# Hybrid recurrent and retention layer with output projection and final normalization

A Trainium2 kernel in Tile, and a series of changes to it. Each change is traced through the code, then its result is given.

The first loop makes two passes `ph` over nine token tiles: TensorE projects split high and low halves of the input, and the vector and scalar engines run the convolution, the gates and the scan, four channel blocks per pass, storing results in `ydram`. The second loop makes two passes over 32 chunks of 128 tokens and computes four retention heads per pass with a running `state`. `sweep` then multiplies `ydram` by `w_out` with seven block products per unit, in two halves `h`; the first half accumulates into `hdram[n]`, which holds the residual rows, and the second adds that and normalizes. Weights and operands share the 28 slots of `big`, staging loads share the six slots of `raws`, and matmuls write the tags a to d of `psp`. Tracked tile accesses generate the semaphores, and `tc.issue_after` adds ordering edges on one engine.

## The inputs

The reference program's inputs, by name, type and shape:

~~~text
x: float32 [1, 4096, 1024]
meta_tokens: float32 [16, 1024]
norm_gain: float32 [1, 1024]
w_in: float32 [1, 1024, 5120]
conv_w: float32 [1, 4, 1024]
conv_b: float32 [1, 1024]
w_rg: float32 [1, 8, 128, 128]
b_rg: float32 [1, 1024]
w_ig: float32 [1, 8, 128, 128]
b_ig: float32 [1, 1024]
lru_lambda: float32 [1, 1024]
ret_norm_gain: float32 [1, 1024]
w_out: float32 [1, 2048, 1024]
final_norm_gain: float32 [1024]
~~~

## The kernel

This version passes the check below.

~~~python
import math
from contextlib import ExitStack
import numpy as np
import concourse.bass as bass
import concourse.tile as tile
from concourse import mybir
from concourse._compat import with_exitstack
F32 = mybir.dt.float32
F32R = mybir.dt.float32r
AF = mybir.ActivationFunctionType
ALU = mybir.AluOpType
PSUM = bass.MemoryType.PSUM
DRAM = bass.MemoryType.DRAM
P = 128
D = 1024
KT = D // P
SEQ = 4096
NM = 16
NT = SEQ // P
HEADS = 8
QK = 64
VD = 128
EPS = 1e-6
LW = 1024
TB = 512
NBIG = 28
@with_exitstack
def hybrid_kernel(ctx: ExitStack, tc: tile.TileContext, xa, x, meta, w_in, w_out,
                  w_rg, w_ig, vecs, fgain, trig, trigm, mask, dec, ident, out):
    nc = tc.nc
    store = nc.sync
    cpool = ctx.enter_context(tc.tile_pool(name="const", bufs=1))
    big = ctx.enter_context(tc.tile_pool(name="big", bufs=NBIG))
    raws = ctx.enter_context(tc.tile_pool(name="raws", bufs=6))
    dpool = ctx.enter_context(tc.tile_pool(name="dpool", bufs=1, space=DRAM))
    psp = ctx.enter_context(tc.tile_pool(name="psp", bufs=2, space=PSUM))
    acd = ctx.enter_context(ExitStack())
    mp = acd.enter_context(tc.tile_pool(name="mp", bufs=2))
    ydram = [dpool.tile([P, 16, P], F32, name=f"ydram{n}") for n in range(NT)]
    def const(shape, name, src=None, dtype=F32):
        t = cpool.tile(shape, dtype, name=name)
        if src is not None:
            nc.sync.dma_start(out=t, in_=src)
        return t
    vec = const([P, 10, 8], "vec", vecs)
    gain = vec[:, 0, :]
    pm_half = const([P, 8], "pm_half")
    nc.vector.memset(pm_half, -0.5)
    rstd = const([P, NT + 1], "rstd")
    ssum = const([P, NT + 1], "ssum")
    state = const([P, 2, VD], "state")
    es = const([P, NT, 2], "es")
    er = const([P, NT], "er")
    carry = const([P, 4], "carry")
    hist = const([P, 4, 3], "hist")
    hb = const([P, 2, 8], "hb")
    wsc = const([P, 16], "wsc")
    c4 = const([P, 8], "c4")
    cm2 = const([P, 8], "cm2")
    def rsqrt_mean(dst, src, np_, cols, scale):
        nc.gpsimd.tensor_scalar(dst, src, scale, EPS, op0=ALU.mult, op1=ALU.add)
        nc.gpsimd.tensor_tensor(dst, dst, pm_half[:np_, :cols], op=ALU.pow)
    def channel_constants():
        nc.vector.tensor_scalar(hb, vec[:, 2:4, :], 0.5, None, op0=ALU.mult)
        nc.vector.memset(wsc[:, 0:8], 0.5)
        nc.vector.tensor_scalar(wsc[:, 8:16], vec[:, 5, :], 0.5, None, op0=ALU.mult)
        lam = vec[:, 4, :]
        tmp = {}
        for nm in ("ee", "nabs", "z", "zp", "w", "w2", "acc", "ml", "sp"):
            tmp[nm] = const([P, 8], "lam_" + nm)
        ee, nabs, z, zp, w, w2, acc, ml, sp = tmp.values()
        nc.vector.memset(ee, math.e)
        nc.scalar.activation(nabs, lam, AF.Abs)
        nc.vector.tensor_scalar(nabs, nabs, -1.0, None, op0=ALU.mult)
        nc.gpsimd.tensor_tensor(z, ee, nabs, op=ALU.pow)
        nc.vector.tensor_scalar(zp, z, 2.0, None, op0=ALU.add)
        nc.vector.reciprocal(zp, zp)
        nc.vector.tensor_tensor(w, z, zp, op=ALU.mult)
        nc.vector.tensor_tensor(w2, w, w, op=ALU.mult)
        nc.vector.memset(acc, 1.0 / 19.0)
        for n in range(17, 0, -2):
            nc.vector.tensor_tensor(acc, acc, w2, op=ALU.mult)
            nc.vector.tensor_scalar(acc, acc, 1.0 / n, None, op0=ALU.add)
        nc.vector.tensor_tensor(acc, acc, w, op=ALU.mult)
        nc.vector.tensor_scalar(ml, lam, -1.0, 0.0, op0=ALU.mult, op1=ALU.max)
        nc.vector.scalar_tensor_tensor(sp, acc, 2.0, ml, op0=ALU.mult, op1=ALU.add)
        nc.vector.tensor_scalar(c4, sp, 2.0, None, op0=ALU.mult)
        nc.vector.tensor_scalar(cm2, sp, -4.0, None, op0=ALU.mult)
    def split(src, hi, lo, scale=None):
        if scale is None:
            nc.scalar.activation(hi, src, AF.Identity)
            return nc.vector.tensor_tensor(lo, src, hi.bitcast(F32), op=ALU.subtract)
        else:
            nc.scalar.activation(hi, src, AF.Identity, scale=scale)
            nc.vector.scalar_tensor_tensor(lo, src, scale, hi.bitcast(F32),
                                           op0=ALU.mult, op1=ALU.subtract)
    def mm3(ps, a, b, start, stop):
        (ah, al), (bh, bl) = a, b
        nc.tensor.matmul(ps, ah, bh, start=start, stop=False)
        nc.tensor.matmul(ps, ah, bl, start=False, stop=False)
        nc.tensor.matmul(ps, al, bh, start=False, stop=stop)
    w_lru = w_in.rearrange("(k p) c -> p k c", p=P)
    idf = None
    def lru_weight(ph, b, kind, fast):
        c0 = kind * LW + (4 * ph + b) * P
        raw = raws.tile([P, KT, P], F32, tag="raw", name="lraw")
        nc.sync.dma_start(out=raw, in_=w_lru[:, :, c0:c0 + P])
        hi = big.tile([P, KT, P], F32R, tag="b", name="lwh")
        lo = big.tile([P, KT, P], F32R, tag="b", name="lwl")
        if fast:
            for k in range(KT):
                split(raw[:, k], hi[:, k], lo[:, k], scale=gain[:, k:k + 1])
        else:
            nc.gpsimd.tensor_tensor(raw, raw, gain.unsqueeze(2).to_broadcast([P, KT, P]), op=ALU.mult)
            split(raw, hi, lo)
        return hi, lo
    def gate_weight(ph):
        raw = raws.tile([P, 2, 4, P], F32, tag="raw", name="graw")
        nc.sync.dma_start(out=raw[:, 0], in_=w_rg[4 * ph:4 * ph + 4].rearrange("h i j -> i h j"))
        nc.sync.dma_start(out=raw[:, 1], in_=w_ig[4 * ph:4 * ph + 4].rearrange("h i j -> i h j"))
        hi = big.tile([P, 2, 4, P], F32R, tag="b", name="gwh")
        lo = big.tile([P, 2, 4, P], F32R, tag="b", name="gwl")
        split(raw, hi, lo)
        return hi, lo
    rws, rxs = {}, {}
    def ret_w(ph, kind, k2):
        if (ph, kind, k2) not in rws:
            raw = raws.tile([P, 2, 512], F32, tag="raw", name="cwraw")
            if kind == 0:
                for s in range(2):
                    c0 = 2048 + 512 * s + 256 * ph
                    nc.sync.dma_start(out=raw[:, :, s * 256:(s + 1) * 256],
                                      in_=w_lru[:, 2 * k2:2 * k2 + 2, c0:c0 + 256])
            else:
                c0 = 2048 + 1024 * kind + 512 * ph
                nc.sync.dma_start(out=raw, in_=w_lru[:, 2 * k2:2 * k2 + 2, c0:c0 + 512])
            hi = big.tile([P, 2, 512], F32R, tag="b", name="cwh")
            lo = big.tile([P, 2, 512], F32R, tag="b", name="cwl")
            for k in range(2):
                split(raw[:, k], hi[:, k], lo[:, k], scale=gain[:, 2 * k2 + k:2 * k2 + k + 1])
            rws[ph, kind, k2] = (hi, lo)
        return rws[ph, kind, k2]
    def ret_x(ph, n):
        if (ph, n) not in rxs:
            if n < 0:
                raw = raws.tile([P, KT, NM], F32, tag="raw", name="mraw")
                nc.sync.dma_start(out=raw, in_=xa[:, :, 0:NM])
                xm = big.tile([P, KT, P], F32R, tag="b", name="xm")
                nc.gpsimd.memset(xm.bitcast(F32), 0.0)
                split(raw, xm[:, :, 0:NM], xm[:, :, 32:32 + NM])
                rxs[ph, n] = xm
            else:
                i = next(j for j, tt in enumerate(ttiles) if n in tt[2])
                o = (n - ttiles[i][2][0]) * P + (NM if i == 0 else 0)
                parts = []
                for s, nm in enumerate(("xhi", "xlo")):
                    t = big.tile([P, KT, P], F32R, tag="b", name=nm)
                    nc.sync.dma_start(out=t.bitcast(F32), in_=xsd[i][s][:, :, o:o + P])
                    parts.append(t)
                rxs[ph, n] = tuple(parts)
        return rxs[ph, n]
    wst = [[[dpool.tile([P, 2, 512], F32, name=f"wst{h}_{i}_{g}") for g in range(2)] for i in range(8)]
           for h in range(2)]
    hdram = [dpool.tile([P, D], F32, name=f"hdram{n}") for n in range(NT)]
    def stage_w(h, k):
        r = []
        for kk in (k, k + 4):
            t = raws.tile([P, 2, 512], F32, tag="raw", name="sraw")
            r0 = (8 * h + kk) * P
            nc.sync.dma_start(out=t, in_=w_out[r0:r0 + P, :].rearrange("p (c d) -> p c d", c=2))
            nc.scalar.activation(t, t, AF.Identity, scale=wsc[:, 8 * h + kk:8 * h + kk + 1])
            r.append(t)
        (b11, b12), (b21, b22) = [(t[:, 0], t[:, 1]) for t in r]
        def put(i, src):
            store.dma_start(out=wst[h][i][k // 2][:, k % 2, :], in_=src)
        put(1, b11)
        put(2, b21)
        put(3, b22)
        nc.vector.tensor_tensor(b11, b12, b11, op=ALU.subtract)
        put(5, b11)
        nc.vector.tensor_tensor(b12, b22, b12, op=ALU.subtract)
        put(7, b12)
        nc.vector.tensor_tensor(b22, b22, b11, op=ALU.subtract)
        put(6, b22)
        nc.vector.tensor_tensor(b21, b21, b22, op=ALU.subtract)
        put(4, b21)
    wo = {}
    xwp = osp = gb = None
    chain = []
    def load(out_, in_):
        with ExitStack() as st:
            if chain:
                st.enter_context(tc.issue_after(chain.pop().ins))
            chain.append(nc.sync.dma_start(out=out_, in_=in_))
    ORDER = ((1, 0), (6, 1), (7, 2), (5, 3), (2, 0), (4, 2), (3, 3))
    def out_w(h, i, g):
        if (h, i, g) not in wo:
            raw = raws.tile([P, 2, 512], F32, tag="raw", name="oraw")
            load(raw, wst[h][i][g])
            pool = xwp if i in (3, 4) or (i, g) == (2, 1) else big
            hi = pool.tile([P, 2, 512], F32R, tag="b", name="owh")
            lo = pool.tile([P, 2, 512], F32R, tag="b", name="owl")
            split(raw, hi, lo)
            wo[h, i, g] = (hi, lo)
        return wo[h, i, g]
    class Unit:
        def __init__(self, h, n0, n1):
            self.h, self.n, self.y, self.raw = h, (n0, n1), {}, None
        def load(self):
            self.raw = []
            for n in self.n:
                t = raws.tile([P, 2, 4, P], F32, tag="raw", name="yraw")
                load(t, ydram[n][:, 8 * self.h:8 * self.h + 8, :].rearrange("p (g k) t -> p g k t", g=2))
                self.raw.append(t)
        def operand(self, i):
            if self.raw is None:
                self.load()
            (a11, a12), (a21, a22) = [(t[:, 0], t[:, 1]) for t in self.raw]
            if i == 6:
                if osp is None:
                    self.s1 = mp.tile([P, 4, P], F32, tag="mm", name="s1", bufs=4)
                else:
                    self.s1 = osp.tile([P, 4, P], F32, name="s1")
                nc.vector.tensor_tensor(self.s1, a21, a22, op=ALU.add)
                nc.vector.tensor_tensor(a21, a11, a21, op=ALU.subtract)
                nc.vector.tensor_tensor(a11, self.s1, a11, op=ALU.subtract)
            elif i == 3:
                nc.vector.tensor_tensor(a12, a12, a11, op=ALU.subtract)
            src = {1: a11, 6: a11, 7: a21, 5: getattr(self, "s1", None), 2: a12, 4: a22, 3: a12}[i]
            t = big.tile([P, 2, 4, P], F32R, tag="b", name="yop")
            self.y[i] = t
            return split(src, t[:, 0], t[:, 1])
    def residual(u):
        u.r = []
        for n in u.n:
            t = raws.tile([P, D], F32, tag="raw", name="xres")
            load(t, hdram[n])
            u.r.append(t)
    def late_unit(u):
        return u.h == 1 and u.n[1] == NT - 1
    def product(u, i, b):
        if i == 1:
            u.g = [psp.tile([P, 512], F32, tag=t, name=f"o{t}") for t in "abcd"]
        if i == 7:
            u.x = [osp.tile([P, D], F32, name=f"h{j}") for j in range(2)]
            if late_unit(u):
                residual(u)
        yt, ps = u.y[i], u.g[b]
        more = i in (2, 3, 4)
        for k in range(4):
            hi, lo = out_w(u.h, i, k // 2)
            ah, al = yt[:, 0, k, :], yt[:, 1, k, :]
            bh, bl = hi[:, k % 2], lo[:, k % 2]
            nc.tensor.matmul(ps, ah, bh, start=k == 0 and not more, stop=False, skip_group_check=more)
            nc.tensor.matmul(ps, ah, bl, start=False, stop=False, skip_group_check=more)
            mm = nc.tensor.matmul(ps, al, bh, start=False, stop=k == 3, skip_group_check=more)
        return mm
    def combine(u, i):
        g = u.g
        if i == 1:
            u.u = osp.tile([P, 512], F32, name="u2")
            nc.scalar.copy(out=u.u, in_=g[0])
            return
        if i == 6:
            return nc.vector.tensor_tensor(u.u, u.u, g[1], op=ALU.add)
        x0, x1 = u.x
        if i == 7:
            return nc.vector.tensor_tensor(x1[:, 512:], u.u, g[2], op=ALU.add)
        add = lambda o, p, q: nc.vector.tensor_tensor(o, p, q, op=ALU.add)
        if i == 5:
            return add(x1[:, 512:], x1[:, 512:], g[3])
        if late_unit(u):
            r0, r1 = u.r
            if i == 2:
                add(r0[:, 512:], r0[:, 512:], u.u)
                add(r1[:, :512], r1[:, :512], u.u)
                add(x1[:, 512:], r1[:, 512:], x1[:, 512:])
                return add(x0[:, :512], r0[:, :512], g[0])
            if i == 4:
                op = add(x1[:, :512], r1[:, :512], g[2])
                finished(u, 1, g[2])
            else:
                op = add(x0[:, 512:], r0[:, 512:], g[3])
                finished(u, 0, g[3])
            return op
        if i == 2:
            return nc.scalar.copy(out=x0[:, :512], in_=g[0])
        if i == 4:
            op = add(x1[:, :512], u.u, g[2])
            finished(u, 1, g[2])
        else:
            op = add(x0[:, 512:], u.u, g[3])
            finished(u, 0, g[3])
        return op
    ending = []
    def finished(u, j, sq):
        t, n = u.x[j], u.n[j]
        if u.h == 0:
            nc.gpsimd.dma_start(out=hdram[n], in_=t, accum_op=ALU.add)
            return
        if not late_unit(u):
            nc.gpsimd.dma_start(out=t, in_=hdram[n], accum_op=ALU.add)
        for c in range(2):
            nc.scalar.activation(sq, t[:, 512 * c:512 * c + 512], AF.Square, accum_out=es[:, n, c:c + 1])
        nc.gpsimd.tensor_scalar(er[:, n:n + 1], es[:, n, 0:1], es[:, n, 1:2], D * EPS,
                                op0=ALU.add, op1=ALU.add)
        nc.gpsimd.tensor_tensor(er[:, n:n + 1], er[:, n:n + 1], pm_half[:, 0:1], op=ALU.pow)
        ending.append((t, n))
    def end(keep=0):
        while len(ending) > keep:
            t, n = ending.pop(0)
            nc.vector.scalar_tensor_tensor(t, t, er[:, n:n + 1], gb, op0=ALU.mult, op1=ALU.mult)
            nc.gpsimd.dma_start(out=out[n * P:(n + 1) * P, :], in_=t)
    steps = []
    for h in range(2):
        for grp in [(0, 2)] + [(2 * v,) for v in range(2, 16)]:
            us = [Unit(h, n, n + 1) for n in grp]
            steps += [(u, i, b) for i, b in ORDER for u in us]
    def sweep():
        ready = 0
        for s, (u, i, b) in enumerate(steps):
            while ready < (8 if s < 4 else min(len(steps), max(10, s + 9))):
                v, j, _ = steps[ready]
                if j not in v.y:
                    sp = v.operand(j)
                ready += 1
            if s == 4:
                for j, _ in ORDER:
                    for g in range(2):
                        out_w(0, j, g)
            mm = product(u, i, b)
            if s == 3:
                yield mm, sp
                for v, j, _ in steps[:3]:
                    combine(v, j)
            if s >= 3:
                op = combine(u, i)
            if i == 5 or (i, u.n[0]) == (6, 4):
                with tc.issue_after(op.ins):
                    end(2 if i == 6 else 0)
            if u.h == 0 and u.n[1] == NT - 1:
                for g in range(2):
                    out_w(1, i, g)
        end()
    bounds = [0, NM + 2 * P] + [NM + 4 * P + TB * i for i in range(8)]
    ttiles = []
    for i in range(len(bounds) - 1):
        lo_, hi_ = bounds[i], bounds[i + 1]
        ttiles.append((lo_, hi_ - lo_, list(range(max(0, (lo_ - NM) // P), (hi_ - NM) // P))))
    xsd = [[dpool.tile([P, KT, tt[1]], F32, name=f"xs{i}_{s}") for s in range(2)]
           for i, tt in enumerate(ttiles)]
    rrow = [dpool.tile([1, TB], F32, name=f"rrow{i}") for i in range(len(ttiles))]
    with ExitStack() as ab:
        tp = ab.enter_context(tc.tile_pool(name="ab_t", bufs=1))
        def stats_tile(n):
            xn = raws.tile([P, D], F32, tag="raw", name="xn")
            if n < 0:
                nc.sync.dma_start(out=xn[:NM], in_=meta)
                nc.scalar.activation(xn[:NM], xn[:NM], AF.Square, accum_out=ssum[:NM, NT:NT + 1])
                rsqrt_mean(rstd[:NM, NT:NT + 1], ssum[:NM, NT:NT + 1], NM, 1, 1.0 / D)
                nc.gpsimd.tensor_copy(out=rstd[32:32 + NM, NT:NT + 1], in_=rstd[:NM, NT:NT + 1])
            else:
                nc.sync.dma_start(out=xn, in_=x[n * P:(n + 1) * P, :])
                nc.scalar.activation(xn, xn, AF.Square, accum_out=ssum[:, n:n + 1])
                rsqrt_mean(rstd[:, n:n + 1], ssum[:, n:n + 1], P, 1, 1.0 / D)
        def stats(i):
            t0, T, tiles = ttiles[i]
            if i == 0:
                stats_tile(-1)
            for n in tiles:
                stats_tile(n)
            if i > 0:
                store.dma_start(out=rrow[i][0, :T].rearrange("(n p) -> p n", p=P),
                                in_=rstd[:, tiles[0]:tiles[-1] + 1])
        def load_rb(ph, i):
            t0, T, tiles = ttiles[i]
            rb = mp.tile([P, TB], F32, tag="rb", name="rb", bufs=2)
            if ph == 0 and i == 0:
                pr = psp.tile([P, TB], F32, tag="c", name="pr")
                nc.tensor.matmul(pr[:, 0:NM], rstd[:NM, NT:NT + 1].to_broadcast([NM, P]), idf[:NM, :NM],
                                 start=True, stop=True)
                for j, n in enumerate(tiles):
                    nc.tensor.matmul(pr[:, NM + j * P:NM + (j + 1) * P],
                                     rstd[:, n:n + 1].to_broadcast([P, P]), idf, start=True, stop=True)
                nc.vector.tensor_copy(out=rb[:, :T], in_=pr[:, :T])
                store.dma_start(out=rrow[i][:, :T], in_=rb[0:1, :T])
            else:
                nc.sync.dma_start(out=rb[:, :T],
                                  in_=rrow[i][:, :T].partition_broadcast(P).rearrange("a b c -> a (b c)"))
            return rb
        def load_x(ph, i, k2):
            t0, T, tiles = ttiles[i]
            kk = slice(2 * k2, 2 * k2 + 2)
            if ph == 1:
                parts = []
                for s, nm in enumerate(("xhi", "xlo")):
                    t = big.tile([P, 2, TB], F32R, tag="b", name=nm)
                    nc.sync.dma_start(out=t[:, :, :T].bitcast(F32), in_=xsd[i][s][:, kk, :])
                    parts.append(t)
                return parts
            raw = raws.tile([P, 2, TB], F32, tag="raw", name="xraw")
            nc.sync.dma_start(out=raw[:, :, :T], in_=xa[:, 2 * k2:2 * k2 + 2, t0:t0 + T])
            hi = big.tile([P, 2, TB], F32R, tag="b", name="xhi")
            lo = big.tile([P, 2, TB], F32R, tag="b", name="xlo")
            if i == 0 and k2 >= 2:
                nc.scalar.activation(hi[:, :, :T], raw[:, :, :T], AF.Identity)
                nc.gpsimd.tensor_tensor(lo[:, :, :T], raw[:, :, :T], hi[:, :, :T].bitcast(F32), op=ALU.subtract)
            else:
                split(raw[:, :, :T], hi[:, :, :T], lo[:, :, :T])
            for s, t in enumerate((hi, lo)):
                store.dma_start(out=xsd[i][s][:, kk, :], in_=t[:, :, :T].bitcast(F32))
            return hi, lo
        def proj(ps, wt, parts, T):
            whi, wlo = wt
            for k in range(KT):
                hi, lo = parts[k // 2]
                mm3(ps[:, :T], (whi[:, k, :], wlo[:, k, :]), (hi[:, k % 2, :T], lo[:, k % 2, :T]),
                    k == 0, k == KT - 1)
        def block_front(ph, i, b, px, rb, T):
            ch = 4 * ph + b
            xl = mp.tile([P, 3 + TB], F32, tag="xlb", name="xlb", bufs=2)
            if i == 0:
                nc.vector.memset(xl[:, 0:3], 0.0)
            else:
                nc.vector.tensor_copy(out=xl[:, 0:3], in_=hist[:, b, :])
            nc.vector.tensor_tensor(xl[:, 3:3 + T], px[:, :T], rb[:, :T], op=ALU.mult)
            nc.vector.tensor_copy(out=hist[:, b, :], in_=xl[:, T:T + 3])
            xc = mp.tile([P, TB], F32, tag="xc", name="xc", bufs=2)
            head = nc.scalar.activation(xc[:, :T], xl[:, 3:3 + T], AF.Identity,
                                 bias=vec[:, 1, ch:ch + 1], scale=vec[:, 9, ch:ch + 1])
            for j in range(3):
                conv = nc.vector.scalar_tensor_tensor(xc[:, :T], xl[:, j:j + T], vec[:, 6 + j, ch:ch + 1],
                                               xc[:, :T], op0=ALU.mult, op1=ALU.add)
            xch = mp.tile([P, TB], F32R, tag="xch", name="xch", bufs=2)
            xcl = mp.tile([P, TB], F32R, tag="xcl", name="xcl", bufs=2)
            split(xc[:, :T], xch[:, :T], xcl[:, :T])
            return xc, xch, xcl, conv, head
        def block_back(ph, gw, st, T):
            b, xc, xch, xcl, pg, rb = st
            ch = 4 * ph + b
            ps = []
            for g in range(2):
                pgt = psp.tile([P, TB], F32, tag="cd"[g], name="pgt")
                mm3(pgt[:, :T], (gw[0][:, g, b, :], gw[1][:, g, b, :]), (xch[:, :T], xcl[:, :T]), True, True)
                ps.append(pgt)
            sg = tp.tile([P, TB], F32, tag="sg", name="sg", bufs=5)
            tg = mp.tile([P, TB], F32, tag="tg", name="tg", bufs=1)
            nc.vector.tensor_tensor(sg[:, :T], pg[:, :T], rb[:, :T], op=ALU.mult)
            nc.scalar.activation(tg[:, :T], sg[:, :T], AF.Tanh, scale=0.5)
            nc.vector.scalar_tensor_tensor(sg[:, :T], tg[:, :T], 1.0, sg[:, :T], op0=ALU.add, op1=ALU.mult)
            a = tp.tile([P, TB], F32, tag="a", name="a", bufs=4)
            t = tp.tile([P, TB], F32, tag="t", name="t", bufs=4)
            m = tp.tile([P, TB], F32, tag="m", name="m", bufs=4)
            nc.scalar.activation(a[:, :T], ps[0][:, :T], AF.Tanh, bias=hb[:, 0, ch:ch + 1], scale=0.5)
            nc.scalar.activation(m[:, :T], ps[1][:, :T], AF.Tanh, bias=hb[:, 1, ch:ch + 1], scale=0.5)
            nc.scalar.activation(t[:, :T], a[:, :T], AF.Tanh, bias=c4[:, ch:ch + 1], scale=c4[:, ch:ch + 1])
            ex = nc.scalar.activation(a[:, :T], a[:, :T], AF.Exp, bias=cm2[:, ch:ch + 1], scale=cm2[:, ch:ch + 1])
            nc.vector.scalar_tensor_tensor(m[:, :T], m[:, :T], 1.0, xc[:, :T], op0=ALU.add, op1=ALU.mult)
            return b, a, t, m, sg, ex
        def tail_roots(backs, T):
            with tc.issue_after(backs[-1][-1].ins):
                for b, a, t, m, sg, ex in backs:
                    nc.scalar.activation(t[:, :T], t[:, :T], AF.Sqrt, scale=0.25)
        def tail(ph, i, back, T, tiles):
            b, a, t, m, sg, ex = back
            ch = 4 * ph + b
            nc.vector.scalar_tensor_tensor(t[:, :T], a[:, :T], 1.0, t[:, :T], op0=ALU.add, op1=ALU.mult)
            nc.vector.tensor_tensor(m[:, :T], m[:, :T], t[:, :T], op=ALU.mult)
            nc.vector.tensor_tensor_scan(t[:, :T], a[:, :T], m[:, :T],
                                         0.0 if i == 0 else carry[:, b:b + 1],
                                         op0=ALU.mult, op1=ALU.add)
            nc.vector.tensor_copy(out=carry[:, b:b + 1], in_=t[:, T - 1:T])
            nc.vector.tensor_tensor(sg[:, :T], sg[:, :T], t[:, :T], op=ALU.mult)
            o = NM if i == 0 else 0
            for j, n in enumerate(tiles):
                store.dma_start(out=ydram[n][:, ch, :], in_=sg[:, o + j * P:o + (j + 1) * P])
        lw, gws, xparts = {}, {}, {}
        def get_w(ph, b, kind, fast=False):
            if (ph, b, kind) not in lw:
                lw[ph, b, kind] = lru_weight(ph, b, kind, fast)
            return lw[ph, b, kind]
        def get_x(ph, i, k2):
            if (ph, i, k2) not in xparts:
                xparts[ph, i, k2] = load_x(ph, i, k2)
            return xparts[ph, i, k2]
        def get_g(ph):
            if ph not in gws:
                gws[ph] = gate_weight(ph)
            return gws[ph]
        last = len(ttiles) - 1
        prev = None
        backs, tails = [], []
        def finish(prev, conv=None):
            nonlocal backs, tails
            ph, gw, st, Tp, pi_, ptiles = prev
            backs.append(block_back(ph, gw, st, Tp))
            if len(backs) == 4:
                tail_roots(backs, Tp)
                tails = [(ph, pi_, bk, Tp, ptiles) for bk in backs]
                backs = []
            if tails and conv is not None:
                with tc.issue_after(conv.ins):
                    tail(*tails.pop(0))
        for ph in range(2):
            for i, (t0, T, tiles) in enumerate(ttiles):
                if ph == 0 and i == 0:
                    get_x(0, 0, 0)
                    get_w(0, 0, 0, True)
                parts = [get_x(ph, i, k2) for k2 in range(4)]
                if ph == 0 and i == 0:
                    get_w(0, 0, 1, True)
                    idf = const([P, P], "idf", ident)
                    get_w(0, 1, 0)
                    get_w(0, 1, 1)
                    stats(0)
                rb = None
                for b in range(4):
                    px = psp.tile([P, TB], F32, tag="a", name="px")
                    proj(px, get_w(ph, b, 0), parts, T)
                    pg = psp.tile([P, TB], F32, tag="b", name="pg")
                    proj(pg, get_w(ph, b, 1), parts, T)
                    if rb is None:
                        rb = load_rb(ph, i)
                        gw = get_g(ph)
                        if ph == 0 and i == 0:
                            channel_constants()
                    xc, xch, xcl, conv, head = block_front(ph, i, b, px, rb, T)
                    if prev is not None:
                        finish(prev, conv)
                    if b == (1 if i else 2) and ph == 0 and i < last:
                        with tc.issue_after(head.ins):
                            stats(i + 1)
                    if i == last:
                        if ph == 0:
                            if b == 0:
                                get_w(1, 0, 0)
                                get_w(1, 0, 1)
                            elif b == 1:
                                for k2 in range(3):
                                    get_x(1, 0, k2)
                            elif b == 2:
                                get_x(1, 0, 3)
                                get_g(1)
                        else:
                            if b == 0:
                                for k2 in range(3):
                                    ret_w(0, 0, k2)
                            elif b == 1:
                                ret_w(0, 0, 3)
                                ret_x(0, -1)
                            elif b == 2:
                                ret_x(0, 0)
                                ret_w(0, 1, 0)
                    prev = (ph, gw, (b, xc, xch, xcl, pg, rb), T, i, tiles)
            if ph == 0:
                get_w(1, 1, 0)
                get_w(1, 1, 1)
            else:
                for k2 in range(1, 4):
                    ret_w(0, 1, k2)
        finish(prev)
        while tails:
            tail(*tails.pop(0))
    with ExitStack() as cd:
        tp = cd.enter_context(tc.tile_pool(name="cd_t", bufs=2, reuse_waits="tile"))
        kp = cd.enter_context(tc.tile_pool(name="cd_c", bufs=2, reuse_waits="tile"))
        pads = []
        for nm in ("qbh", "qbl", "sbh", "sbl"):
            t = kp.tile([P, 2, 2, P], F32R, name=nm, bufs=1)
            nc.gpsimd.memset(t.bitcast(F32), 0.0)
            pads.append(t)
        qbh, qbl, sbh, sbl = pads
        def transpose4(dst, src):
            sv = src.rearrange("p (a g e) -> p a g e", a=4, g=4)
            for g in range(4):
                for q in range(4):
                    ins = nc.vector.transpose(dst[32 * g:32 * g + 32, :, 32 * q:32 * q + 32],
                                              sv[32 * q:32 * q + 32, :, g, :])
            return ins
        def state_parts():
            for j in range(2):
                r = slice(64 * j, 64 * j + 64)
                nc.scalar.copy(out=sbh[r, :, j, :], in_=state[r])
                nc.vector.tensor_tensor(sbl[r, :, j, :], state[r], sbh[r, :, j, :].bitcast(F32), op=ALU.subtract)
        late = []
        for ph in range(2):
            wts = {}
            def weights(kind):
                return [ret_w(ph, kind, k2) for k2 in range(4)]
            def proj(kind, xs):
                wt = weights(kind)
                ps = psp.tile([P, 512], F32, tag="abb"[kind], name=f"ps{kind}")
                xh, xl = xs
                for k in range(KT):
                    hi, lo = wt[k // 2]
                    mm3(ps, (xh[:, k, :], xl[:, k, :]), (hi[:, k % 2], lo[:, k % 2]), k == 0, k == KT - 1)
                return ps
            def proj_meta(kind, xm, c0):
                wt = weights(kind)
                ps = psp.tile([P, 512], F32, tag="ab"[kind], name=f"psm{kind}")
                for k in range(KT):
                    for s in range(2):
                        nc.tensor.matmul(ps[:, c0:], xm[:, k, :], wt[k // 2][s][:, k % 2, c0:],
                                         start=(k == 0 and s == 0), stop=(k == KT - 1 and s == 1))
                rm, rm32 = rstd[:NM, NT:NT + 1], rstd[32:32 + NM, NT:NT + 1]
                t = mp.tile([NM, 512], F32, tag="mm", name="mt", bufs=4)
                nc.scalar.activation(t[:, c0:], ps[32:32 + NM, c0:], AF.Identity, scale=rm32)
                r = mp.tile([NM, 512], F32, tag="mm", name="mr", bufs=4)
                nc.vector.scalar_tensor_tensor(r[:, c0:], ps[:NM, c0:], rm, t[:, c0:], op0=ALU.mult, op1=ALU.add)
                return r
            def rope(src, tg, rows, h0, h1, col, dcols):
                nh = h1 - h0
                pv = src[:rows, h0 * QK:h1 * QK].rearrange("p (h d) -> p h d", d=QK)
                m1 = mp.tile([P, 8, QK], F32, tag="tg", name="m1", bufs=1)
                m2 = mp.tile([P, 8, QK], F32, tag="xc", name="m2")
                rd = mp.tile([P, 8, QK], F32, tag="rb", name="rd")
                if col is None:
                    sc = dcols
                else:
                    sc = mp.tile([P, 8], F32, tag="sc", name="sc")
                    nc.gpsimd.tensor_scalar(sc, dcols, rstd[:, col:col + 1], None, op0=ALU.mult)
                nc.vector.tensor_tensor(m1[:rows, h0:h1], pv, tg[:rows, 0:64].unsqueeze(1).to_broadcast([rows, nh, QK]),
                                        op=ALU.mult)
                for s in range(2):
                    nc.vector.tensor_tensor(
                        m2[:rows, h0:h1, 32 * s:32 * s + 32], pv[:, :, 32 - 32 * s:64 - 32 * s],
                        tg[:rows, 64 + 32 * s:96 + 32 * s].unsqueeze(1).to_broadcast([rows, nh, 32]), op=ALU.mult)
                nc.vector.tensor_tensor(m1[:rows, h0:h1], m1[:rows, h0:h1], m2[:rows, h0:h1], op=ALU.add)
                nc.vector.tensor_tensor(rd[:rows, h0:h1], m1[:rows, h0:h1],
                                        sc.unsqueeze(2).to_broadcast([rows, nh, QK]), op=ALU.mult)
                return rd
            def front_qk(n):
                cur = {"n": n, "xs": ret_x(ph, n)}
                tg = mp.tile([P, 128], F32, tag="trig", name="tg")
                with tc.issue_after(nc.sync.dma_start(out=tg, in_=trig[n]).ins):
                    if ph == 0:
                        store.dma_start(out=hdram[n], in_=x[n * P:(n + 1) * P, :])
                    elif n % 3 == 2 and n < 24:
                        stage_w(n // 12, n // 3 % 4)
                pqk = proj(0, cur["xs"])
                rd = rope(pqk, tg, P, 0, 8, n, dc[:, 0, :])
                kn = tp.tile([P, 2, 256], F32R, tag="kn", name="kn")
                split(rd[:, 4:8].rearrange("p h d -> p (h d)"), kn[:, 0], kn[:, 1])
                cur["rd"], cur["kn"] = rd, kn
                return cur
            def front_v(cur):
                n = cur["n"]
                pv_ = proj(1, cur["xs"])
                v = mp.tile([P, 512], F32, tag="xc", name="v")
                nc.scalar.activation(v, pv_, AF.Identity, scale=rstd[:, n:n + 1])
                cur["v"] = v
                if n < NT - 1:
                    vh = mp.tile([P, 512], F32R, tag="xch", name="vh")
                    vl = mp.tile([P, 512], F32R, tag="xcl", name="vl")
                    split(v, vh, vl)
                    cur["vs"] = (vh, vl)
            def front_g(cur):
                n = cur["n"]
                pg = proj(2, cur["xs"])
                gs = tp.tile([P, 512], F32, tag="gs", name="gs")
                th = tp.tile([P, 512], F32, tag="th", name="th", bufs=1)
                hr = tp.tile([P, 1], F32, tag="hr", name="hr")
                nc.gpsimd.tensor_scalar(hr, rstd[:, n:n + 1], 0.5, None, op0=ALU.mult)
                nc.scalar.activation(th, pg, AF.Tanh, scale=hr)
                nc.scalar.activation(gs, pg, AF.Identity, scale=rstd[:, n:n + 1])
                nc.vector.scalar_tensor_tensor(gs, th, 1.0, gs, op0=ALU.add, op1=ALU.mult)
                cur["gs"] = gs
                pT = tp.tile([P, 4, P], F32, tag="pT", name="pT", bufs=1)
                cur["tr"] = transpose4(pT, cur["rd"].rearrange("p h d -> p (h d)"))
                qh = tp.tile([P, 4, P], F32R, tag="qh", name="qh")
                ql = tp.tile([P, 4, P], F32R, tag="ql", name="ql")
                split(pT, qh, ql)
                for j in range(2):
                    r = slice(64 * j, 64 * j + 64)
                    nc.scalar.copy(out=qbh[r, :, j, :], in_=pT[r, 0:2, :])
                    nc.scalar.copy(out=qbl[r, :, j, :], in_=ql[r, 0:2, :].bitcast(F32))
                cur["q"] = (qh, ql)
            def back_s(st):
                qh, ql = st["q"]
                pS = psp.tile([P, 4, P], F32, tag="c", name="pS")
                for p2 in range(2):
                    mm3(pS[:, 2 * p2:2 * p2 + 2, :], (qh[:, 2 + p2, :], ql[:, 2 + p2, :]),
                        (qbh[:, p2], qbl[:, p2]), True, True)
                sm = tp.tile([P, 4, P], F32, tag="sm", name="sm")
                nc.vector.tensor_tensor(sm, pS, msk.rearrange("p (h c) -> p h c", c=P), op=ALU.mult)
                st["sm"] = sm
            def back_o(st):
                n, sm, v, kn = st["n"], st["sm"], st["v"], st["kn"]
                qh, ql = st["q"]
                po = psp.tile([P, 4, VD], F32, tag="d", name="po")
                for p2 in range(2):
                    mm3(po[:, 2 * p2:2 * p2 + 2, :], (qh[:, p2, :], ql[:, p2, :]), (sbh[:, p2], sbl[:, p2]),
                        True, False)
                    for j in range(2):
                        h = 2 * p2 + j
                        nc.tensor.matmul(po[:, h, :], sm[:, h, :], v[:, h * VD:(h + 1) * VD],
                                         start=False, stop=(j == 1))
                if n < NT - 1:
                    vh, vl = st["vs"]
                    pkv = psp.tile([P, 2, 2, VD], F32, tag="d", name="pkv")
                    for p2 in range(2):
                        c = slice(p2 * 128, p2 * 128 + 128)
                        c2 = slice(p2 * 256, p2 * 256 + 256)
                        mm3(pkv[:, p2], (kn[:, 0, c], kn[:, 1, c]), (vh[:, c2], vl[:, c2]), True, True)
                    for p2 in range(2):
                        for j in range(2):
                            r = slice(64 * j, 64 * j + 64)
                            nc.vector.scalar_tensor_tensor(state[r, p2, :], state[r, p2, :], dc[r, 2, p2:p2 + 1],
                                                           pkv[r, p2, j, :], op0=ALU.mult, op1=ALU.add)
                    state_parts()
                mv = tp.tile([P, 4, 2], F32, tag="mv", name="mv")
                bs = tp.tile([P, 4, 6], F32, tag="bs", name="bs")
                for h in range(4):
                    nc.vector.bn_stats(bs[:, h, :], po[:, h, :])
                    nc.vector.bn_aggr(mv[:, h, :], bs[:, h, :])
                rs = tp.tile([P, 4], F32, tag="rs", name="rs")
                rsqrt_mean(rs, mv[:, :, 1], P, 4, 1.0)
                nb = tp.tile([P, 4], F32, tag="nb", name="nb")
                nc.gpsimd.tensor_tensor(nb, mv[:, :, 0], rs, op=ALU.mult)
                nc.gpsimd.tensor_scalar(nb, nb, -1.0, None, op0=ALU.mult)
                on = mp.tile([P, 4, VD], F32, tag="xlb", name="on")
                for h in range(4):
                    nc.scalar.activation(on[:, h, :], po[:, h, :], AF.Identity, bias=nb[:, h:h + 1],
                                         scale=rs[:, h:h + 1])
                st["on"] = on
            def back_g(st):
                on = st["on"]
                nc.vector.tensor_tensor(on, on, st["gs"].rearrange("p (h d) -> p h d", d=VD), op=ALU.mult)
            def back_y(st, ph=ph):
                n, on = st["n"], st["on"]
                yt = mp.tile([P, 4, P], F32, tag="mm", name="yt", bufs=4)
                py = psp.tile([P, 4, P], F32, tag="c", name="py")
                for h in range(4):
                    nc.tensor.transpose(py[:, h, :], on[:, h, :], idf)
                nc.scalar.copy(out=yt, in_=py)
                store.dma_start(out=ydram[n][:, 8 + 4 * ph:12 + 4 * ph, :], in_=yt)
            msk = kp.tile([P, 4 * P], F32, tag="msk", name="msk", bufs=1)
            dc = mp.tile([P, 3, 8], F32, tag="dc", name="dc")
            tgm = mp.tile([P, 128], F32, tag="trig", name="tgm")
            weights(0)
            xm = ret_x(ph, -1)
            nc.sync.dma_start(out=tgm[:NM], in_=trigm)
            nc.sync.dma_start(out=dc, in_=dec[ph])
            nc.sync.dma_start(out=msk, in_=mask[ph])
            mk = proj_meta(0, xm, 256)
            cur = front_qk(0)
            rdm = rope(mk, tgm, NM, 4, 8, None, dc[:NM, 1, 4:8])
            mv_ = proj_meta(1, xm, 0)
            vm = mv_
            front_v(cur)
            pkv = psp.tile([P, 2, 2, VD], F32, tag="d", name="pkvm")
            for h in range(4):
                p2, j = divmod(h, 2)
                nc.tensor.matmul(pkv[64 * j:64 * j + 64, p2, j, :], rdm[:NM, 4 + h, :], vm[:, h * VD:(h + 1) * VD],
                                 start=True, stop=True)
            for j in range(2):
                r = slice(64 * j, 64 * j + 64)
                nc.scalar.copy(out=state[r], in_=pkv[r, :, j, :])
            state_parts()
            front_g(cur)
            with tc.issue_after(cur["tr"].ins):
                for st, bg, by in late:
                    bg(st)
                    by(st)
            prev, prev2 = cur, None
            for n in range(1, NT + 1):
                cur = front_qk(n) if n < NT else None
                if n == NT - 1:
                    if ph == 0:
                        for k2 in range(4):
                            ret_w(1, 0, k2)
                    else:
                        for g in range(2):
                            out_w(0, 1, g)
                back_s(prev)
                if cur is not None:
                    front_v(cur)
                if n == NT - 1:
                    if ph == 0:
                        ret_x(1, -1)
                        for k2 in range(4):
                            ret_w(1, 1, k2)
                    else:
                        for g in range(2):
                            out_w(0, 6, g)
                if cur is not None:
                    front_g(cur)
                if n == NT - 1:
                    if ph == 0:
                        ret_x(1, 0)
                    else:
                        for g in range(2):
                            out_w(0, 7, g)
                back_o(prev)
                if ph == 0 and n == NT:
                    late = [(prev2, back_g, back_y), (prev, back_g, back_y)]
                elif prev2 is not None:
                    with tc.issue_after((cur or prev)["tr"].ins):
                        back_g(prev2)
                        back_y(prev2)
                prev, prev2 = cur, prev
            if ph == 1:
                sw = sweep()
                mark, sp = next(sw)
                with tc.issue_after(sp.ins):
                    back_g(prev2)
                with tc.issue_after(mark.ins):
                    back_y(prev2)
    acd.close()
    with ExitStack() as ee_:
        xwp = ee_.enter_context(tc.tile_pool(name="e_w", bufs=10, reuse_waits="tile"))
        osp = ee_.enter_context(tc.tile_pool(name="e_s", bufs=2, reuse_waits="tile"))
        gb = osp.tile([P, D], F32, name="gb", bufs=1)
        nc.sync.dma_start(out=gb, in_=fgain.partition_broadcast(P).rearrange("a b c -> a (b c)"))
        nc.vector.tensor_scalar(gb, gb, math.sqrt(D), None, op0=ALU.mult)
        for _ in sw:
            pass
def _tables():
    f = np.float32
    half = QK // 2
    inv = (10000.0 ** (-np.arange(half, dtype=np.float64) / half)).astype(f)
    ang = (np.arange(NM + SEQ, dtype=f)[:, None] * inv[None, :]).astype(f).astype(np.float64)
    cos, sin = np.cos(ang), np.sin(ang)
    tab = np.concatenate([cos, cos, -sin, sin], axis=1).astype(f)
    trigm = tab[:NM]
    trig = tab[NM:].reshape(NT, P, 128)
    lg = np.log1p(-np.exp2(-5.0 - np.arange(HEADS, dtype=np.float64)))
    idx = np.arange(P, dtype=np.float64)
    mask = np.zeros((2, P, 4, P))
    dec = np.zeros((2, P, 3, 8))
    for h in range(HEADS):
        ph, j = divmod(h, 4)
        ok = idx[None, :] >= idx[:, None]
        mask[ph, :, j, :] = np.where(ok, np.exp(-P * lg[h]), 0.0)
        dec[ph, :, 0, j] = np.exp((idx + 1.0) * lg[h])
        dec[ph, :, 0, 4 + j] = np.exp((P - 1.0 - idx) * lg[h]) * QK ** -0.5
        dec[ph, :NM, 1, 4 + j] = np.exp((NM - 1.0 - idx[:NM]) * lg[h]) * QK ** -0.5
    for ph in range(2):
        for p2 in range(2):
            for j in range(2):
                dec[ph, 64 * j:64 * j + 64, 2, p2] = np.exp(P * lg[4 * ph + 2 * p2 + j])
    return trig, trigm, mask.reshape(2, P, 4 * P).astype(f), dec.astype(f)
def kernel(**inputs):
    import concourse.bacc as _bacc
    from concourse.bass_utils import run_bass_kernel_spmd as _run
    i = {k: np.asarray(v) for k, v in inputs.items()}
    x = i["x"][0]
    col = lambda v: v.reshape(8, P).T
    trig, trigm, mask, dec = _tables()
    vecs = np.stack([col(i["norm_gain"][0]), col(i["conv_b"][0]), col(i["b_rg"][0]), col(i["b_ig"][0]),
                     col(i["lru_lambda"][0]), col(i["ret_norm_gain"][0])]
                    + [col(i["conv_w"][0, j]) for j in range(4)], axis=1)
    arrays = {
        "xa": np.concatenate([i["meta_tokens"], x]).reshape(NM + SEQ, KT, P).transpose(2, 1, 0),
        "x": x,
        "meta": i["meta_tokens"],
        "w_in": i["w_in"][0],
        "w_out": i["w_out"][0],
        "w_rg": i["w_rg"][0],
        "w_ig": i["w_ig"][0],
        "vecs": vecs,
        "fgain": i["final_norm_gain"].reshape(1, D),
        "trig": trig,
        "trigm": trigm,
        "mask": mask,
        "dec": dec,
        "ident": np.eye(P, dtype=np.float32),
    }
    nc = _bacc.Bacc("TRN2", target_bir_lowering=False, num_devices=1)
    feed, args = {}, []
    for name, a in arrays.items():
        a = np.ascontiguousarray(a)
        feed[f"in_{name}_dram"] = a
        args.append(nc.dram_tensor(f"in_{name}_dram", a.shape, mybir.dt.from_np(a.dtype),
                                   kind="ExternalInput").ap())
    args.append(nc.dram_tensor("out_0_dram", (SEQ, D), F32, kind="ExternalOutput").ap())
    with tile.TileContext(nc, schedule_with_timeline_sim=True) as tc:
        hybrid_kernel(tc, *args)
    r = _run(nc, [feed], core_ids=[0])
    return r.results[0]["out_0_dram"].reshape(1, SEQ, D)
~~~

## The check

Each version is built for the chip and then run in the instruction-level simulator with its race detector on. The run must end, and the outputs must be finite and agree with the reference within bounds. A version can fail by a data race (a PSUM bank conflict among them), a semaphore race, a deadlock, NaN or inf, wrong values, a read of memory that it has not written, or a refusal by the build. The simulator fills memory that was never written with NaN and refuses most reads of bytes that still belong to an earlier tile. Tile gives a tile its slot at its first write; tiles of one tag take their slots in the order in which the code first writes them, while other ready work may be reordered; a deadlock over slots is found when the kernel is built.

## Change 1, to the kernel above

~~~diff
--- before.py
+++ after.py
@@ -155,7 +155,7 @@
                 parts = []
                 for s, nm in enumerate(("xhi", "xlo")):
                     t = big.tile([P, KT, P], F32R, tag="b", name=nm)
-                    nc.sync.dma_start(out=t.bitcast(F32), in_=xsd[i][s][:, :, o:o + P])
+                    nc.sync.dma_start(out=t, in_=xsd[i][s][:, :, o:o + P])
                     parts.append(t)
                 rxs[ph, n] = tuple(parts)
         return rxs[ph, n]
@@ -347,7 +347,7 @@
     for i in range(len(bounds) - 1):
         lo_, hi_ = bounds[i], bounds[i + 1]
         ttiles.append((lo_, hi_ - lo_, list(range(max(0, (lo_ - NM) // P), (hi_ - NM) // P))))
-    xsd = [[dpool.tile([P, KT, tt[1]], F32, name=f"xs{i}_{s}") for s in range(2)]
+    xsd = [[dpool.tile([P, KT, tt[1]], F32R, name=f"xs{i}_{s}") for s in range(2)]
            for i, tt in enumerate(ttiles)]
     rrow = [dpool.tile([1, TB], F32, name=f"rrow{i}") for i in range(len(ttiles))]
     with ExitStack() as ab:
@@ -395,7 +395,7 @@
                 parts = []
                 for s, nm in enumerate(("xhi", "xlo")):
                     t = big.tile([P, 2, TB], F32R, tag="b", name=nm)
-                    nc.sync.dma_start(out=t[:, :, :T].bitcast(F32), in_=xsd[i][s][:, kk, :])
+                    nc.sync.dma_start(out=t[:, :, :T], in_=xsd[i][s][:, kk, :])
                     parts.append(t)
                 return parts
             raw = raws.tile([P, 2, TB], F32, tag="raw", name="xraw")
@@ -408,7 +408,7 @@
             else:
                 split(raw[:, :, :T], hi[:, :, :T], lo[:, :, :T])
             for s, t in enumerate((hi, lo)):
-                store.dma_start(out=xsd[i][s][:, kk, :], in_=t[:, :, :T].bitcast(F32))
+                store.dma_start(out=xsd[i][s][:, kk, :], in_=t[:, :, :T])
             return hi, lo
         def proj(ps, wt, parts, T):
             whi, wlo = wt
~~~

The DRAM tiles `xsd` are declared as F32R instead of F32, and the three sync-queue transfers that write and read them drop their `bitcast(F32)`. Two things are to be checked: whether a `nc.sync` DMA with F32R on both sides counts as a plain copy that this queue may issue, and whether the `xhi` and `xlo` bytes reloaded from `xsd` equal the ones that `load_x` stored.

`hi` and `lo` in `load_x` are F32R tiles of `big`, and `xsd` now has F32R too. `store` is `nc.sync`. The first transfer reached with the new types is in `get_x(0, 0, 0)`: after the split, the loop over `(hi, lo)` runs `store.dma_start(out=xsd[i][s][:, kk, :], in_=t[:, :, :T])` with `s` = 0, the `xhi` tile and `T` = 272. The Trainium skill, page "DMA: Bandwidth & Descriptors", says that a float32r source is read as float32, so a float32r destination always casts, and that a cast may be issued from GpSimd alone. Equal types on both sides are therefore no plain copy, and the sync queue may not issue this one.

F32 and F32R elements are four bytes, and the slices `kk` and `o:o + P` are unchanged, so the addressing would return the stored elements. That question is never reached. The two reloads, in `load_x` for `ph == 1` and in `ret_x`, also have F32R destinations on `nc.sync`, but the code comes to them after this store. The build stops at the store of `xhi`.

Verdict: the build refuses it.

Result: the version was refused by the build.

~~~text
ValueError: only gpsimd can initiate dmas that cast (dtypes that differ, or float32r to float32r), but attempted to cast in_=AP(tensor=Tile(name='xhi_215', shape=VecI64([128, 2, 512]), dtype=dt.float32r, base_partition=0, manual_sbuf_range=None, manual_base_name=None, donated_from=None), offset=0, ap=[[1024, 128], [512, 2], [1, 272]], const_val=None, runtime_checks=(), dep_tracking_offset=None) to out=AP(tensor=Tile(name='xs0_0_183', shape=VecI64([128, 8, 272]), dtype=dt.float32r, base_partition=0, manual_sbuf_range=None, manual_base_name=None, donated_from=None), offset=0, ap=[[2176, 128], [272, 2], [1, 272]], const_val=None, runtime_checks=(), dep_tracking_offset=None)
  line 878, in kernel: hybrid_kernel(tc, *args)
  line 507, in hybrid_kernel: get_x(0, 0, 0)
  line 484, in get_x: xparts[ph, i, k2] = load_x(ph, i, k2)
[cut]
~~~

## Change 2, to the kernel above

~~~diff
--- before.py
+++ after.py
@@ -25,7 +25,7 @@
 TB = 512
 NBIG = 28
 @with_exitstack
-def hybrid_kernel(ctx: ExitStack, tc: tile.TileContext, xa, x, meta, w_in, w_out,
+def hybrid_kernel(ctx: ExitStack, tc: tile.TileContext, xa, xt, x, meta, w_in, w_out,
                   w_rg, w_ig, vecs, fgain, trig, trigm, mask, dec, ident, out):
     nc = tc.nc
     store = nc.sync
@@ -150,14 +150,13 @@
                 split(raw, xm[:, :, 0:NM], xm[:, :, 32:32 + NM])
                 rxs[ph, n] = xm
             else:
-                i = next(j for j, tt in enumerate(ttiles) if n in tt[2])
-                o = (n - ttiles[i][2][0]) * P + (NM if i == 0 else 0)
-                parts = []
-                for s, nm in enumerate(("xhi", "xlo")):
-                    t = big.tile([P, KT, P], F32R, tag="b", name=nm)
-                    nc.sync.dma_start(out=t.bitcast(F32), in_=xsd[i][s][:, :, o:o + P])
-                    parts.append(t)
-                rxs[ph, n] = tuple(parts)
+                raw = raws.tile([P, KT, P], F32, tag="raw", name="xraw")
+                nc.sync.dma_start(out=raw, in_=xt[n])
+                hi = big.tile([P, KT, P], F32R, tag="b", name="xhi")
+                lo = big.tile([P, KT, P], F32R, tag="b", name="xlo")
+                nc.scalar.activation(hi, raw, AF.Identity)
+                nc.gpsimd.tensor_tensor(lo, raw, hi.bitcast(F32), op=ALU.subtract)
+                rxs[ph, n] = (hi, lo)
         return rxs[ph, n]
     wst = [[[dpool.tile([P, 2, 512], F32, name=f"wst{h}_{i}_{g}") for g in range(2)] for i in range(8)]
            for h in range(2)]
@@ -347,8 +346,6 @@
     for i in range(len(bounds) - 1):
         lo_, hi_ = bounds[i], bounds[i + 1]
         ttiles.append((lo_, hi_ - lo_, list(range(max(0, (lo_ - NM) // P), (hi_ - NM) // P))))
-    xsd = [[dpool.tile([P, KT, tt[1]], F32, name=f"xs{i}_{s}") for s in range(2)]
-           for i, tt in enumerate(ttiles)]
     rrow = [dpool.tile([1, TB], F32, name=f"rrow{i}") for i in range(len(ttiles))]
     with ExitStack() as ab:
         tp = ab.enter_context(tc.tile_pool(name="ab_t", bufs=1))
@@ -388,16 +385,8 @@
                 nc.sync.dma_start(out=rb[:, :T],
                                   in_=rrow[i][:, :T].partition_broadcast(P).rearrange("a b c -> a (b c)"))
             return rb
-        def load_x(ph, i, k2):
+        def load_x(i, k2):
             t0, T, tiles = ttiles[i]
-            kk = slice(2 * k2, 2 * k2 + 2)
-            if ph == 1:
-                parts = []
-                for s, nm in enumerate(("xhi", "xlo")):
-                    t = big.tile([P, 2, TB], F32R, tag="b", name=nm)
-                    nc.sync.dma_start(out=t[:, :, :T].bitcast(F32), in_=xsd[i][s][:, kk, :])
-                    parts.append(t)
-                return parts
             raw = raws.tile([P, 2, TB], F32, tag="raw", name="xraw")
             nc.sync.dma_start(out=raw[:, :, :T], in_=xa[:, 2 * k2:2 * k2 + 2, t0:t0 + T])
             hi = big.tile([P, 2, TB], F32R, tag="b", name="xhi")
@@ -407,8 +396,6 @@
                 nc.gpsimd.tensor_tensor(lo[:, :, :T], raw[:, :, :T], hi[:, :, :T].bitcast(F32), op=ALU.subtract)
             else:
                 split(raw[:, :, :T], hi[:, :, :T], lo[:, :, :T])
-            for s, t in enumerate((hi, lo)):
-                store.dma_start(out=xsd[i][s][:, kk, :], in_=t[:, :, :T].bitcast(F32))
             return hi, lo
         def proj(ps, wt, parts, T):
             whi, wlo = wt
@@ -481,7 +468,7 @@
             return lw[ph, b, kind]
         def get_x(ph, i, k2):
             if (ph, i, k2) not in xparts:
-                xparts[ph, i, k2] = load_x(ph, i, k2)
+                xparts[ph, i, k2] = load_x(i, k2)
             return xparts[ph, i, k2]
         def get_g(ph):
             if ph not in gws:
@@ -852,6 +839,7 @@
                     + [col(i["conv_w"][0, j]) for j in range(4)], axis=1)
     arrays = {
         "xa": np.concatenate([i["meta_tokens"], x]).reshape(NM + SEQ, KT, P).transpose(2, 1, 0),
+        "xt": x.reshape(NT, P, KT, P).transpose(0, 3, 2, 1),
         "x": x,
         "meta": i["meta_tokens"],
         "w_in": i["w_in"][0],
~~~

The spilled halves in `xsd` are removed; `load_x` splits `xa` in both phases, and `ret_x` loads a host-made array `xt` and splits it on the scalar and GPSIMD engines. Two things are to be checked: whether `xt[n]` has the partition, block and token order that `proj` expects, and whether the added `xraw` tiles get their turns in the six slots of `raws`.

`x.reshape(NT, P, KT, P).transpose(0, 3, 2, 1)` puts row 128n + t, column 128k + p of `x` at `xt[n]` position (p, k, t). `proj` uses `xh[:, k, :]` as the stationary operand, and `w_lru` holds row 128k + p at (p, k). Partition and block agree, and the last axis is the token. The meta rows are not in `xt`, so the old offset of 16 has no counterpart.

In the retention loop `big` holds 3 × 4 × 2 = 24 weight tiles and two pairs of `xhi` and `xlo`, 28 in all. One `xraw` per chunk keeps its `raws` slot until the scalar copy and the GPSIMD subtraction have read it. For `big` slots they wait for tiles written earlier, normally an older pair, freed by the third `proj` of an older chunk, which needs no later `raws` tile. The `sraw` pair comes after that `xraw` and drains through its DRAM stores.

In the recurrent loop 16 weight, 2 gate and 8 input tiles make 26. Four `xraw` tiles fit six slots and drain as the previous tile's projections release their inputs, in both passes; at the change of pass, where they are loaded early, they drain as finished blocks release their weights.

Verdict: it passes the check.

Result: the version passed the check.

## Change 3, on top of change 2

~~~diff
--- before.py
+++ after.py
@@ -89,7 +89,7 @@
     def split(src, hi, lo, scale=None):
         if scale is None:
             nc.scalar.activation(hi, src, AF.Identity)
-            return nc.vector.tensor_tensor(lo, src, hi.bitcast(F32), op=ALU.subtract)
+            nc.vector.tensor_tensor(lo, src, hi.bitcast(F32), op=ALU.subtract)
         else:
             nc.scalar.activation(hi, src, AF.Identity, scale=scale)
             nc.vector.scalar_tensor_tensor(lo, src, scale, hi.bitcast(F32),
@@ -167,7 +167,7 @@
             t = raws.tile([P, 2, 512], F32, tag="raw", name="sraw")
             r0 = (8 * h + kk) * P
             nc.sync.dma_start(out=t, in_=w_out[r0:r0 + P, :].rearrange("p (c d) -> p c d", c=2))
-            nc.scalar.activation(t, t, AF.Identity, scale=wsc[:, 8 * h + kk:8 * h + kk + 1])
+            nc.gpsimd.tensor_scalar(t, t, wsc[:, 8 * h + kk:8 * h + kk + 1], None, op0=ALU.mult)
             r.append(t)
         (b11, b12), (b21, b22) = [(t[:, 0], t[:, 1]) for t in r]
         def put(i, src):
@@ -175,13 +175,13 @@
         put(1, b11)
         put(2, b21)
         put(3, b22)
-        nc.vector.tensor_tensor(b11, b12, b11, op=ALU.subtract)
+        nc.gpsimd.tensor_tensor(b11, b12, b11, op=ALU.subtract)
         put(5, b11)
-        nc.vector.tensor_tensor(b12, b22, b12, op=ALU.subtract)
+        nc.gpsimd.tensor_tensor(b12, b22, b12, op=ALU.subtract)
         put(7, b12)
-        nc.vector.tensor_tensor(b22, b22, b11, op=ALU.subtract)
+        nc.gpsimd.tensor_tensor(b22, b22, b11, op=ALU.subtract)
         put(6, b22)
-        nc.vector.tensor_tensor(b21, b21, b22, op=ALU.subtract)
+        nc.gpsimd.tensor_tensor(b21, b21, b22, op=ALU.subtract)
         put(4, b21)
     wo = {}
     xwp = osp = gb = None
@@ -227,8 +227,8 @@
                 nc.vector.tensor_tensor(a12, a12, a11, op=ALU.subtract)
             src = {1: a11, 6: a11, 7: a21, 5: getattr(self, "s1", None), 2: a12, 4: a22, 3: a12}[i]
             t = big.tile([P, 2, 4, P], F32R, tag="b", name="yop")
+            split(src, t[:, 0], t[:, 1])
             self.y[i] = t
-            return split(src, t[:, 0], t[:, 1])
     def residual(u):
         u.r = []
         for n in u.n:
@@ -321,7 +321,7 @@
             while ready < (8 if s < 4 else min(len(steps), max(10, s + 9))):
                 v, j, _ = steps[ready]
                 if j not in v.y:
-                    sp = v.operand(j)
+                    v.operand(j)
                 ready += 1
             if s == 4:
                 for j, _ in ORDER:
@@ -329,7 +329,7 @@
                         out_w(0, j, g)
             mm = product(u, i, b)
             if s == 3:
-                yield mm, sp
+                yield mm
                 for v, j, _ in steps[:3]:
                     combine(v, j)
             if s >= 3:
@@ -539,6 +539,10 @@
                                 ret_x(0, 0)
                                 ret_w(0, 1, 0)
                     prev = (ph, gw, (b, xc, xch, xcl, pg, rb), T, i, tiles)
+                    if ph == 1 and i < 8 and b == 2:
+                        stage_w(i // 4, i % 4)
+                        for n in range(4 * i, 4 * i + 4):
+                            store.dma_start(out=hdram[n], in_=x[n * P:(n + 1) * P, :])
             if ph == 0:
                 get_w(1, 1, 0)
                 get_w(1, 1, 1)
@@ -619,11 +623,7 @@
             def front_qk(n):
                 cur = {"n": n, "xs": ret_x(ph, n)}
                 tg = mp.tile([P, 128], F32, tag="trig", name="tg")
-                with tc.issue_after(nc.sync.dma_start(out=tg, in_=trig[n]).ins):
-                    if ph == 0:
-                        store.dma_start(out=hdram[n], in_=x[n * P:(n + 1) * P, :])
-                    elif n % 3 == 2 and n < 24:
-                        stage_w(n // 12, n // 3 % 4)
+                nc.sync.dma_start(out=tg, in_=trig[n])
                 pqk = proj(0, cur["xs"])
                 rd = rope(pqk, tg, P, 0, 8, n, dc[:, 0, :])
                 kn = tp.tile([P, 2, 256], F32R, tag="kn", name="kn")
@@ -788,9 +788,8 @@
                 prev, prev2 = cur, prev
             if ph == 1:
                 sw = sweep()
-                mark, sp = next(sw)
-                with tc.issue_after(sp.ins):
-                    back_g(prev2)
+                mark = next(sw)
+                back_g(prev2)
                 with tc.issue_after(mark.ins):
                     back_y(prev2)
     acd.close()
~~~

The `stage_w` calls and `hdram` copies move from `front_qk` into the second `ph` pass of the recurrent loop, `stage_w` computes on GPSIMD, and `back_g(prev2)` loses its ordering edge. Two things are to be checked: whether the `sraw` pairs obtain and release `raws` slots among the loop's other loads, and whether the new indices write every `wst` and `hdram` tile before its first reader.

A `stage_w` call takes two `sraw` tiles. In the second `ph` pass, while i < 8, the other `raws` tiles are four `xraw` per token tile and the early `lraw`. An `xraw` is released by its split into `big`, which waits for the previous tile's projections; those read no later `raws` tile. An `sraw` needs no `big` slot: its GPSIMD operations work in place, and its readers are those operations and the seven stores of `put`. Four `xraw` and two `sraw` fill six slots, and each drains without needing a later `raws` tile.

`stage_w(i // 4, i % 4)` for i = 0 to 7 covers both halves and k = 0 to 3, and `k // 2`, `k % 2` fill every part of each `wst` that `ORDER` names. `range(4 * i, 4 * i + 4)` covers `hdram[0]` to `hdram[31]`. All this precedes the retention loop, hence `out_w` and `finished`, and the tracked accesses to these DRAM tiles order each reader after its writers. In-place subtractions follow the stores of the old values through the same tracking.

`back_g(prev2)` still waits for `on` and `gs`; the lost edge only ordered issue. It takes no slot.

Verdict: it passes the check.

Result: the version passed the check.

## Change 4, on top of change 3

~~~diff
--- before.py
+++ after.py
@@ -216,10 +216,7 @@
                 self.load()
             (a11, a12), (a21, a22) = [(t[:, 0], t[:, 1]) for t in self.raw]
             if i == 6:
-                if osp is None:
-                    self.s1 = mp.tile([P, 4, P], F32, tag="mm", name="s1", bufs=4)
-                else:
-                    self.s1 = osp.tile([P, 4, P], F32, name="s1")
+                self.s1 = raws.tile([P, 4, P], F32, tag="raw", name="s1")
                 nc.vector.tensor_tensor(self.s1, a21, a22, op=ALU.add)
                 nc.vector.tensor_tensor(a21, a11, a21, op=ALU.subtract)
                 nc.vector.tensor_tensor(a11, self.s1, a11, op=ALU.subtract)
@@ -318,7 +315,7 @@
     def sweep():
         ready = 0
         for s, (u, i, b) in enumerate(steps):
-            while ready < (8 if s < 4 else min(len(steps), max(10, s + 9))):
+            while ready < (4 if s < 4 else min(len(steps), s + 10)):
                 v, j, _ = steps[ready]
                 if j not in v.y:
                     v.operand(j)
~~~

The tile `s1` moves from `mp` and `osp` into the shared tag of `raws`, and `sweep` prepares four operands ahead at first and ten from step 4. Two things are to be checked: whether the 28 slots of `big` hold the `yop` tiles ahead plus the resident weights, and whether the six slots of `raws` hold two units' `yraw` and `s1` until their last readers.

`out_w` keeps four tiles each for i = 1, 6, 7, 5 and two for (2, 0) in `big`: 18. From step 4 on, step s prepares the operand of step s + 9, so ten `yop` tiles are live. 18 + 10 = 28 fits.

A half has 16 × 7 = 112 steps; steps 105 to 111 belong to `Unit(0, 30, 31)`, and the pair `Unit(1, 0, 1)`, `Unit(1, 2, 3)` follows. Step 103 loads two `yraw`, step 104 two more. Step 105 takes the first `s1`; the two `oraw` of `out_w(1, 1, g)` pass through the sixth slot. Step 106 takes the second `s1`, then calls `out_w(1, 6, 0)`, whose `oraw` finds 4 + 2 = 6 slots held.

The first slot to come free is the first `s1`, read by `operand(5)` at step 109; the `yraw` wait for `operand(4)` or `operand(3)`, later still. That `operand(5)` first writes a `yop` of tag "b". `owh` and `owl` of (1, 6, 0) have the same tag and stand earlier in the code, so they must be written first, by a split that reads the waiting `oraw`. The `oraw` waits for `s1`, `s1` for `yop`, `yop` for `owh`, and `owh` for `oraw`.

Verdict: it deadlocks.

Result: the version deadlocked.

~~~text
DeadlockException: Deadlock detected!
Tile oraw_23150 (needed by I-23151, InstDMACopy from kernel.py::193) is waiting for a slot of tag 'raw' of pool 'raws' (bufs=6); all of that tag's slots are held by s1_23093, s1_23130, yraw_23051, yraw_23053, yraw_23072, yraw_23074.
If the tiles on a line above must be live at the same time, raise bufs= for their tag or give some of them another tag.
  line 861, in kernel: with tile.TileContext(nc, schedule_with_timeline_sim=True) as tc:
~~~

## Change 5, on top of change 3

~~~diff
--- before.py
+++ after.py
@@ -216,10 +216,7 @@
                 self.load()
             (a11, a12), (a21, a22) = [(t[:, 0], t[:, 1]) for t in self.raw]
             if i == 6:
-                if osp is None:
-                    self.s1 = mp.tile([P, 4, P], F32, tag="mm", name="s1", bufs=4)
-                else:
-                    self.s1 = osp.tile([P, 4, P], F32, name="s1")
+                self.s1 = osp.tile([P, 4, P], F32, name="s1")
                 nc.vector.tensor_tensor(self.s1, a21, a22, op=ALU.add)
                 nc.vector.tensor_tensor(a21, a11, a21, op=ALU.subtract)
                 nc.vector.tensor_tensor(a11, self.s1, a11, op=ALU.subtract)
@@ -318,21 +315,20 @@
     def sweep():
         ready = 0
         for s, (u, i, b) in enumerate(steps):
-            while ready < (8 if s < 4 else min(len(steps), max(10, s + 9))):
+            while ready < (2 if s < 2 else min(len(steps), s + 10)):
                 v, j, _ = steps[ready]
                 if j not in v.y:
                     v.operand(j)
                 ready += 1
-            if s == 4:
+            if s == 2:
                 for j, _ in ORDER:
                     for g in range(2):
                         out_w(0, j, g)
             mm = product(u, i, b)
-            if s == 3:
+            if s == 1:
                 yield mm
-                for v, j, _ in steps[:3]:
-                    combine(v, j)
-            if s >= 3:
+                combine(steps[0][0], 1)
+            if s:
                 op = combine(u, i)
             if i == 5 or (i, u.n[0]) == (6, 4):
                 with tc.issue_after(op.ins):
~~~

The tile `s1` now always comes from `osp`, and `sweep` yields after two products with two operands prepared, then prepares ten steps ahead. Two things are to be checked: whether `osp` is already a pool at the first `operand(6)` call, and whether `big` has slots for the ten `yop` tiles ahead beside the weights that `out_w` keeps there.

`steps` begins with i = 1 for `Unit(0, 0, 1)` and `Unit(0, 2, 3)`, then i = 6. For s < 2 the loop prepares two operands, both `operand(1)`, which touch no `osp` tile. The generator yields at s = 1, before `combine(steps[0][0], 1)`. It resumes in `for _ in sw`, after `xwp` and `osp` have been assigned, and the closures read those variables anew. The first `operand(6)` runs at s = 2 and finds a pool. Two `s1` tiles fit its `bufs=2`; the next one comes at s = 6, after both `operand(5)` calls of s = 2.

At s = 2 `big` holds 12 weight tiles for i = 1, 6, 7 and twelve `yop`: 24. `out_w` adds four for i = 5 and two for (2, 0). Four slots are free, and products 0 and 1 release two `yop`, so all six fit. Afterwards 18 weights and the ten `yop` of steps s to s + 9 make 28.

In `raws` two units hold at most four `yraw`, which leaves two slots for the `oraw` tiles, also when half 1 begins. The other ten weight tiles fill `xwp`.

Verdict: it passes the check.

Result: the version passed the check.

## Change 6, to the kernel above

~~~diff
--- before.py
+++ after.py
@@ -155,7 +155,7 @@
                 parts = []
                 for s, nm in enumerate(("xhi", "xlo")):
                     t = big.tile([P, KT, P], F32R, tag="b", name=nm)
-                    nc.sync.dma_start(out=t.bitcast(F32), in_=xsd[i][s][:, :, o:o + P])
+                    nc.sync.dma_start(out=t, in_=xsd[i][s][:, :, o:o + P])
                     parts.append(t)
                 rxs[ph, n] = tuple(parts)
         return rxs[ph, n]
~~~

In `ret_x`, the load of `xhi` and `xlo` from `xsd` now writes the F32R tile directly instead of through its F32 view. Two things are to be checked: whether a `nc.sync` DMA from the F32 tile `xsd` to an F32R destination is a transfer that this queue may issue, and whether the loaded bytes stay the rounded halves that `load_x` stored.

`xsd` stays F32, and `load_x` still stores on the first pass and reloads on the second through `bitcast(F32)`, so those transfers have F32 on both sides. The changed line in `ret_x` has an F32 source, `xsd[i][s][:, :, o:o + P]`, and as destination `t`, an F32R tile of `big`. The Trainium skill, page "DMA: Bandwidth & Descriptors", counts a transfer whose types differ, and any with a float32r destination, as a cast, and leaves casts to GpSimd. `nc.sync` may not issue it.

The first call that comes to the line is `ret_x(0, 0)`, at `i == last` of the second pass, `b == 2`. The call `ret_x(0, -1)` before it takes the other branch and loads an F32 `mraw`. For n = 0 the search gives `i` = 0 and `o` = 16, and `s` = 0 makes the tile `xhi`.

As to the bytes, `load_x` stored halves already rounded to F32R, four bytes each, at the columns that `o:o + P` selects; their value is not what decides. The build refuses the transfer into `xhi` before anything runs.

Verdict: the build refuses it.

Result: the version was refused by the build.

~~~text
ValueError: only gpsimd can initiate dmas that cast (dtypes that differ, or float32r to float32r), but attempted to cast in_=AP(tensor=Tile(name='xs0_0_183', shape=VecI64([128, 8, 272]), dtype=dt.float32, base_partition=0, manual_sbuf_range=None, manual_base_name=None, donated_from=None), offset=16, ap=[[2176, 128], [272, 8], [1, 128]], const_val=None, runtime_checks=(), dep_tracking_offset=None) to out=AP(tensor=Tile(name='xhi_7682', shape=VecI64([128, 8, 128]), dtype=dt.float32r, base_partition=0, manual_sbuf_range=None, manual_base_name=None, donated_from=None), offset=0, ap=[[1024, 128], [128, 8], [1, 128]], const_val=None, runtime_checks=(), dep_tracking_offset=None)
  line 878, in kernel: hybrid_kernel(tc, *args)
  line 552, in hybrid_kernel: ret_x(0, 0)
  line 158, in ret_x: nc.sync.dma_start(out=t, in_=xsd[i][s][:, :, o:o + P])
~~~
